# A change to a kernel

A Trainium2 kernel in raw Bass. Each change is traced through the code before it is run; then its result is given, and at the end why.

## The inputs

From the reference program:

~~~python
D_MODEL = 1024
BATCH = 1
SEQ = 512
DEPTH = 2
N_MIXERS = 2
N_SSM_LAYERS = (DEPTH + 1) // 2
N_ATT_LAYERS = DEPTH // 2
SSM_WIDTH = D_MODEL // 2
SSM_CH = 16
SSM_GROUPS = SSM_WIDTH // SSM_CH
SSM_STATE = 64
DT_MIN, DT_MAX = 1e-3, 1e-1
HEAD_DIM = 64
N_HEADS = D_MODEL // HEAD_DIM
N_KV_HEADS = N_HEADS // 4
KV_GROUP = N_HEADS // N_KV_HEADS
IDX_HEADS = max(4, D_MODEL // 128)
IDX_DIM = 64
TOPK_MAX = 256
Q_BLOCK = 128
ROPE_THETA = 10000.0
ATT_SPLITS = (N_HEADS * HEAD_DIM, N_KV_HEADS * HEAD_DIM, N_KV_HEADS * HEAD_DIM,
              IDX_HEADS * IDX_DIM, IDX_DIM, IDX_HEADS)
ATT_IN_COLS = sum(ATT_SPLITS)
D_FF = 4 * D_MODEL
NORM_EPS = 1e-6
DEPTH_2 = 1
GRID_W = 64
CTX_LEN = 256
A_HEADS = 8
A_KV_HEADS = 2
A_GROUP = A_HEADS // A_KV_HEADS
A_WIDTH = A_HEADS * HEAD_DIM
B_HEADS = 4
B_V_DIM = 2 * HEAD_DIM
B_WIDTH = B_HEADS * B_V_DIM
N_BRANCH = 2
A_Q_COLS = A_HEADS * HEAD_DIM
A_KV_COLS = A_KV_HEADS * HEAD_DIM
B_QK_COLS = B_HEADS * 2 * HEAD_DIM
def setup_inputs(seed=0):
    out = dict(first_inputs(seed))
    for name, value in second_inputs(seed + 1).items():
        if name != "x":
            out[name + "_2"] = value
    return out
def setup_inputs(seed=0):
    import zlib
    import numpy as np
    out = dict(_drawn_inputs(seed))
    spreads = {}
    factors = {'ssm_lam_re': 8.0,
     'ctx_2': 5.786,
     'b_ada_2': 4.837,
     'norm_attn_2': 8.0,
     'q_norm_a_2': 8.0,
     'k_norm_a_2': 8.0,
     'q_norm_b_2': 8.0,
     'k_norm_b_2': 8.0,
     'lambda_q1_2': 8.0,
     'lambda_k1_2': 8.0,
     'lambda_q2_2': 8.0,
     'lambda_k2_2': 8.0,
     'subln_b_2': 8.0,
     'norm_mlp_2': 4.029,
     'router_b_2': 8.0,
     'b_gate_2': 8.0,
     'b_up_2': 8.0,
     'b_down_2': 46.318}
    for name, (base, spread) in spreads.items():
        noise = np.random.default_rng([zlib.crc32(name.encode()), seed]).standard_normal(out[name].shape)
        drawn = base * np.exp(spread * noise) if base else spread * noise
        out[name] = __import__('jax').numpy.asarray(drawn.astype(out[name].dtype))
    for name, factor in factors.items():
        out[name] = (out[name] * factor).astype(out[name].dtype)
    return out
~~~

## The kernel

This version passes the check below. Parts that the changes do not touch are left out, as marked.

~~~python
from contextlib import ExitStack
import numpy as np
import concourse.bass as bass
from concourse import mybir
F32 = mybir.dt.float32
F32R = mybir.dt.float32r
I32 = mybir.dt.int32
U32 = mybir.dt.uint32
ALU = mybir.AluOpType
ACT = mybir.ActivationFunctionType
AX = mybir.AxisListType
P = 128
D = 1024
DT = D // P
S = 512
ST = S // P
CTX = 256
CT = CTX // P
NB = 512
NSLOT = 3
CHUNK = 8 * NB
# ... lines 22 to 26 left out
HD = 64
NH = 16
NKV = 4
IH = 8
TOPK = 128
EPS = 1e-6
AH = 8
BH = 4
KEYS = S + CTX
KT2 = KEYS // P
# ... lines 37 to 39 left out
NK = 4
# ... lines 41 to 82 left out
        self.sem, self.n = sem, 0
# ... lines 84 to 105 left out
class Kernel:
# ... lines 107 to 112 left out
        def sb_both(name, width, parts=1):
# ... lines 114 to 120 left out
        operand, (self.operand_r,) = sb_both("operand", DT * KEYS + 2 * D)
        self.operand = operand[:, :]
        self.turned = operand[:, 0:DT * KEYS].rearrange("p (k s) -> p k s", k=DT)
# ... lines 124 to 126 left out
        self.arena, self.arena_r = sb_both("arena", 9 * CHUNK, 9)
        self.ring = self.arena[:, 0:NSLOT * CHUNK].rearrange("p (n c) -> p n c", n=NSLOT)
        self.work = self.arena[:, (NSLOT + 1) * CHUNK:9 * CHUNK]
        self.small, (self.small_r,) = sb_both("small", 2304)
# ... lines 131 to 138 left out
        self.turned_flat = self.turned.rearrange("p k s -> p (k s)")
# ... lines 140 to 143 left out
        self.psum = ctx.enter_context(nc.psum_tensor("banks", [P, 8, NB], F32))
        self.loaded = [self.sem(f"weights_in_slot{i}") for i in range(NSLOT)]
    def sem(self, name):
        self.stage_sems.append(self.nc.alloc_semaphore(name=name))
        return self.stage_sems[-1]
    def col(self, name, i=0, n=None):
        at, width = COLS[name]
        return self.cols[:, at + i:at + (i + n if n else width)]
    def cst(self, name):
        at, width = CONST[name]
        return self.const[:, at:at + width]
# ... lines 155 to 166 left out
        at = slice((m % 2) * PIECE, (m % 2 + 1) * PIECE)
# ... lines 168 to 179 left out
    def parts(self, n, m, tiles):
# ... lines 181 to 202 left out
def norm_turned(k, tag, src, tiles, at, scale, shift=None, split=False, ahead=None):
    nc = k.nc
    rows = k.work[:, 16384:16384 + ST * D].rearrange("p (t d) -> p t d", t=ST)
# ... lines 206 to 209 left out
    with nc.Block() as block:
        @block.scalar
        def _(act):
# ... lines 213 to 218 left out
            for d in range(DT if split else 0):
                act.wait_ge(transposed, d + 1)
                nc.scalar.activation(k.x_high[:, d, :], k.psum[:, d, :], ACT.Identity,
                                     scale=scale[:, d:d + 1]).then_inc(placed_act, 1)
            for d in range(1, 1 if split else DT, 2):
                act.wait_ge(transposed, d + 1)
                nc.scalar.activation(k.turned[:, d, at:at + n], k.psum[:, d, 0:n], ACT.Identity,
                                     scale=scale[:, d:d + 1],
                                     bias=shift[:, d:d + 1] if shift is not None else 0.0)
# ... lines 228 to 257 left out
                    i = nc.tensor.transpose(k.psum[:, d, t * P:(t + 1) * P], rows[:, t, d * P:(d + 1) * P], k.cst("ident"))
# ... lines 259 to 261 left out
def project_residual(k, tag, chunk0, chunks, lhs, row, normed):
# ... lines 263 to 268 left out
    row_in, high, low, used, product, squares, mean_ready, root_ready, rstd_ready, scaled, added = (k.sem(f"{tag}_{n}") for n in names)
    pieces = 2 * chunks
    banks = lambda t: k.psum[:, 2 * t:2 * t + 2, :].rearrange("p b s -> p (b s)")
# ... lines 272 to 350 left out
    high, low, used, product, clipped, squared = (k.sem(f"{tag}_{n}") for n in names)
# ... lines 352 to 404 left out
def ssm_parameters(k):
# ... lines 406 to 417 left out
    with nc.Block() as block:
# ... lines 419 to 487 left out
        def _(pe):
# ... lines 489 to 494 left out
            for part in range(2):
                pe.wait_ge(bbar_ready, part + 1)
                flat = bbar[:, part].rearrange("p j c -> p (j c)")
                for i in range(WT):
                    t = nc.tensor.transpose(k.psum[:, 4 + part, i * P:(i + 1) * P], flat[:, i * P:(i + 1) * P], k.cst("ident"))
# ... lines 500 to 573 left out
def ssm_scan(k):
# ... lines 575 to 587 left out
    with nc.Block() as block:
# ... lines 589 to 619 left out
        def _(pool):
            for s in range(NJ + 2):
                if s < NJ:
                    re, im = input_bufs(s)
                    _, _, z_in, spare = bufs(s)
# ... lines 625 to 631 left out
                    nc.gpsimd.tensor_tensor(z_in, z_in, spare, ALU.subtract).then_inc(zin_im, 1)
# ... lines 633 to 639 left out
        def _(dve):
            V = nc.vector
            for s in range(NJ + 2):
                if s < NJ:
                    re, im = input_bufs(s)
                    z_in, spare, _, _ = bufs(s)
# ... lines 646 to 649 left out
                    V.tensor_tensor(spare, sin[:, s, :], im, ALU.mult).then_inc(in_dve, 1)
                    dve.wait_ge(in_dve, s + 1)
                    V.tensor_tensor(z_in, z_in, spare, ALU.add).then_inc(zin_re, 1)
# ... lines 653 to 671 left out
def ssm_gate(k):
    nc = k.nc
    y, z, gate, gated = (k.work[:, 2048 * i:2048 * (i + 1)].rearrange("p (n s) -> p n s", n=WT) for i in range(4))
    summed, gelu, product, opened = (k.sem(f"ssm_{n}") for n in ("summed", "gelu", "glu_product", "glu_opened"))
# ... lines 676 to 708 left out
HUGE = 3e38
# ... lines 710 to 724 left out
def attention_project(k, a):
# ... lines 726 to 728 left out
    units = [(c, t) for c in range(5) for t in range(ST)]
    tiles = {0: 4, 1: 4, 2: NKV, 3: 4, 4: 1}
    place = {0: ("q", 0), 1: ("q", 4), 2: ("k", 0), 3: ("qi", 0), 4: ("ki", 0)}
    names = ("high", "low", "used", "product", "staged", "turned", "placed", "rope")
    high, low, used, product, staged, turned, placed, chain = (k.sem(f"att_{n}") for n in names)
# ... lines 734 to 736 left out
        slot, at = (first + m // 2) % NSLOT, slice((m % 2) * PIECE, (m % 2 + 1) * PIECE) if m < 8 else slice(0, DT * 72)
        return k.ring[:, slot, at], k.arena_r[slot][:, at], k.arena_r[NSLOT][:, (m % 2) * PIECE:(m % 2) * PIECE + at.stop - at.start]
    with nc.Block() as block:
# ... lines 740 to 745 left out
        def _(pe):
            def turn(n):
                c, t = units[n]
                pe.wait_ge(staged, n + 1)
                if n >= 2:
                    pe.wait_ge(placed, n - 1)
                for f in range(tiles[c]):
                    i = nc.tensor.transpose(k.psum[:, 4 + n % 2, f * P:(f + 1) * P],
                                            a["staged"][:, n % 2, f * P:(f + 1) * P], k.cst("ident"))
                i.then_inc(turned, 1)
# ... lines 756 to 785 left out
        def _(act):
            def split_high(m):
                chunk = first + m // 2
                act.wait_ge(k.loaded[chunk % NSLOT], 16 * (chunk // NSLOT + 1))
# ... lines 790 to 792 left out
                nc.scalar.activation(w_high, raw, ACT.Copy).then_inc(high, 1)
            split_high(1)
            for n, (c, t) in enumerate(units):
# ... lines 796 to 799 left out
                act.wait_ge(turned, n + 1)
                m = tiles[c]
                nc.scalar.activation(a[name][:, f0:f0 + m, t * P:(t + 1) * P],
                                     k.psum[:, 4 + n % 2, 0:m * P].rearrange("p (f s) -> p f s", f=m), ACT.Copy,
                                     scale=HD ** -0.5 if name == "q" else 1.0).then_inc(placed, 1)
        @block.vector
        def _(dve):
# ... lines 807 to 827 left out
            for n, (c, t) in enumerate(units):
# ... lines 829 to 834 left out
                if n >= 2:
                    dve.wait_ge(turned, n - 1)
# ... lines 837 to 852 left out
def attention_select(k, a):
    nc = k.nc
    units = [(i, h) for i in range(1, ST) for h in range(IH)]
    relu = k.turned_flat[:, 0:2048].rearrange("p (b s) -> p b s", b=4)
    score = k.turned_flat[:, 2048:2048 + 3 * S].rearrange("p (t s) -> p t s", t=3)
    best = k.small[:, 0:24].rearrange("p (t c) -> p t c", t=3)
    product, clipped, summed, causal, chain = (k.sem(f"idx_{n}") for n in ("product", "clipped", "summed", "causal", "chain"))
    with nc.Block() as block:
        @block.tensor
        def _(pe):
            for n, (i, h) in enumerate(units):
                r, keys = HD * (h % 2), (i + 1) * P
                if n >= 4:
                    pe.wait_ge(clipped, n - 3)
                nc.tensor.matmul(k.psum[:, n % 4, 0:keys], a["qi"][r:r + HD, h // 2, i * P:(i + 1) * P],
                                 a["ki"][r:r + HD, 0, 0:keys], start=True, stop=True).then_inc(product, 1)
        @block.scalar
        def _(act):
            for n, (i, h) in enumerate(units):
# ... lines 872 to 877 left out
        def _(pool):
            nc.gpsimd.memset(a["bias"][:, 0, 0:P], 0.0).then_inc(causal, 1)
            pool.wait_ge(causal, 1)
            nc.gpsimd.affine_select(out=a["bias"][:, 0, 0:P], in_=a["bias"][:, 0, 0:P], pattern=[[-1, P]],
                                    compare_op=ALU.is_ge, fill=NEG, base=0, channel_multiplier=1).then_inc(causal, 1)
            for i in range(1, ST):
                pool.wait_ge(summed, IH * i)
                own = score[:, i - 1, i * P:(i + 1) * P]
# ... lines 886 to 888 left out
        def _(dve):
            own, V = Count(chain), nc.vector
            for i in range(1, ST):
                keys = (i + 1) * P
                for h in range(IH):
                    n = (i - 1) * IH + h
                    s = score[:, i - 1, 0:keys]
                    dve.wait_ge(clipped, n + 1)
                    w = a["wi"][:, i, h:h + 1]
                    if h == 0:
                        j = V.tensor_scalar(s, relu[:, n % 4, 0:keys], w, None, ALU.mult)
                    else:
                        dve.wait_ge(summed, n)
                        j = V.scalar_tensor_tensor(out=s, in0=relu[:, n % 4, 0:keys], scalar=w, in1=s,
                                                   op0=ALU.mult, op1=ALU.add)
                    j.then_inc(summed, 1)
            dve.wait_ge(causal, 1 + ST)
            later = range(1, ST)
            s = {i: score[:, i - 1, 0:(i + 1) * P] for i in later}
            found, taken = {}, {}
            for r in range(TOPK // 8):
                for i in later:
                    if r:
                        dve.wait_ge(own.sem, taken[i])
                    found[i] = own.by(V.max(best[:, i - 1, :], s[i]))
                for i in later:
                    dve.wait_ge(own.sem, found[i])
                    taken[i] = own.by(V.match_replace(s[i], best[:, i - 1, :], s[i], TAKEN))
            for i in later:
                dve.wait_ge(own.sem, taken[i])
                V.tensor_scalar(a["bias"][:, i, 0:(i + 1) * P], s[i], TAKEN, NEG, ALU.not_equal, ALU.mult)
# ... lines 920 to 1016 stand in the diff
    b = {}
    def take(name, at, tiles, width):
        b[name] = w[:, at:at + tiles * width].rearrange("p (f s) -> p f s", f=tiles)
        return at + tiles * width
    at = take("qa", 0, 4, S)
    at = take("ka", at, 2, KEYS)
    at = take("qb", at, BH, S)
    at = take("kb", at, BH, KEYS)
    at = take("va", at, KT2, P)
    at = take("vb", at, KT2, BH * P)
    b["free"] = w[:, at:16384]
    at = take("ya", 16384, 4, S)
    at = take("yb", at, BH, S)
    return b
@stage
def modulation(k):
    nc = k.nc
    m = k.mod[:, :].rearrange("p (m d w) -> p m d w", m=N_MOD, w=2)
    scale = k.affine[:, :].rearrange("p (n d) -> p n d", n=6)
    diag = k.work[:, 0:2 * D].rearrange("p (g d) -> p g d", g=2)
    chain, prods, sums, exps, diags, rows = (k.sem(f"mod_{n}") for n in ("chain", "prods", "sums", "exps", "diags", "rows"))
    lam_prod, lam_exp = k.stat[:, 0:2], k.stat[:, 2:4]
    context = k.work[:, 2 * D:2 * D + CT * D].rearrange("p (t d) -> p t d", t=CT)
    context_in = k.sem("context_in")
    with nc.Block() as block:
        @block.sync
        def _(sp):
            sp.dma_start(context, k.io["ctx"].rearrange("(t p) d -> p t d", p=P)).then_inc(context_in, 16)
            sp.dma_start(k.head_gains, k.io["rows"][8, 0:4 * HD].partition_broadcast(P)).then_inc(context_in, 16)
            sp.wait_ge(context_in, 32)
        @block.vector
        def _(dve):
# ... lines 1049 to 1052 left out
            for g, mod in enumerate((2, 5)):
                for d in range(DT):
                    V.tensor_scalar(diag[:, g, d * P:(d + 1) * P], k.cst("ident"), m[:, mod, d, 0:1], None,
                                    ALU.mult).then_inc(diags, 1)
            for n, (base, sh, sc, w) in enumerate((("norm_attn", 0, 1, 0), ("norm_attn", 0, 1, 1), ("norm_mlp", 3, 4, 0))):
                V.tensor_copy(scale[:, 2 * n + 1], m[:, sh, :, w])
                own.then_wait(dve, V.tensor_scalar(scale[:, 2 * n], m[:, sc, :, w], 1.0, None, ALU.add))
                own.then_wait(dve, V.tensor_tensor(scale[:, 2 * n], scale[:, 2 * n], k.col(base), ALU.mult))
# ... lines 1061 to 1063 left out
            for n in range(4):
                dve.wait_ge(rows, n + 1)
                V.tensor_copy(k.gate_rows[:, n * NB:(n + 1) * NB], k.psum[:, n, :])
        @block.tensor
        def _(pe):
            pe.wait_ge(prods, 1)
            nc.tensor.matmul(k.psum[:, 4, 0:2], k.cst("ones"), lam_prod, start=True, stop=True).then_inc(sums, 1)
            for g in range(2):
                for half in range(2):
                    pe.wait_ge(diags, DT * g + 4 * half + 4)
                    nc.tensor.matmul(k.psum[:, 2 * g + half, :], k.cst("ones"), diag[:, g, half * NB:(half + 1) * NB],
                                     start=True, stop=True).then_inc(rows, 1)
        @block.scalar
        def _(act):
            act.wait_ge(sums, 1)
            nc.scalar.activation(lam_exp, k.psum[:, 4, 0:2], ACT.Exp).then_inc(exps, 1)
    return context
@stage
def blend_project(k, b):
    nc = k.nc
    first = FIRST["qa"]
    units = ([("qa", t) for t in range(ST)] + [("kva", t) for t in range(ST + CT)] + [("qb", t) for t in range(ST)]
# ... lines 1086 to 1090 left out
    free = b["free"][:, 0:3584].rearrange("p (n c) -> p n c", n=7)
# ... lines 1092 to 1097 left out
    small = late[:, 2, 0:96].rearrange("p (n c) -> p n c", c=8)
# ... lines 1099 to 1102 left out
    product, copied, squared, meaned, rooted, staged_s, turned, placed, chain, v_copied = (k.sem(f"blend_{n}") for n in names)
# ... lines 1104 to 1106 left out
    with nc.Block() as block:
# ... lines 1108 to 1113 left out
        def _(pe):
            for n in range(len(units) + 2):
# ... lines 1116 to 1126 left out
                if 0 <= m < M:
                    c, t = units[m]
                    pe.wait_ge(staged_s, m + 1)
                    if m >= 2:
                        pe.wait_ge(placed, m - 1)
# ... lines 1132 to 1134 left out
                    i.then_inc(turned, 1)
        @block.scalar
        def _(act):
            for n in range(len(units) + 3):
                if n < len(units):
# ... lines 1140 to 1142 left out
                    if c == "vb":
                        nc.scalar.activation(b["vb"][:, t, :], ps, ACT.Copy).then_inc(copied, 1)
                    else:
# ... lines 1146 to 1148 left out
                        nc.scalar.activation(raw[n % 2][:, 0:wd], ps[:, 0:wd], ACT.Copy).then_inc(copied, 1)
# ... lines 1150 to 1155 left out
                if 0 <= m < M:
                    c, t = units[m]
                    tiles = 2 if c == "kva" else 4
                    act.wait_ge(turned, m + 1)
                    dst = b["ka" if c == "kva" else c]
                    nc.scalar.activation(dst[:, :, token0(t):token0(t) + P],
                                         k.psum[:, 4 + m % 2, 0:tiles * P].rearrange("p (f s) -> p f s", f=tiles),
                                         ACT.Copy, scale=HD ** -0.5 if c[0] == "q" else 1.0).then_inc(placed, 1)
        @block.vector
        def _(dve):
# ... lines 1166 to 1168 left out
            for m in range(M + 1):
                if m < M:
                    c, t = units[m]
                    heads = 2 if c == "kva" else 8
                    dve.wait_ge(squared, m + 1)
                    own.then_wait(dve, V.tensor_reduce(ssq[m % 2][:, 0:heads], heads_of(squares[m % 2], heads), AX.X, ALU.add))
# ... lines 1175 to 1179 left out
                c, t = units[n]
# ... lines 1181 to 1184 left out
                own.then_wait(dve, V.reciprocal(r, root[n % 2][:, 0:heads]))
# ... lines 1186 to 1189 left out
                if c == "kva":
                    V.tensor_copy(b["va"][:, t, :], raw[n % 2][:, P:2 * P])
                if n >= 2:
                    dve.wait_ge(turned, n - 1)
# ... lines 1194 to 1200 left out
                else:
                    own.then_wait(dve, V.tensor_tensor(y, y, gain, ALU.mult))
                    yp = y.rearrange("p h (c two) -> p h c two", two=2)
                    a1 = heads_of(m1, heads).rearrange("p h (c two) -> p h c two", two=2)
                    a2 = heads_of(m2, heads).rearrange("p h (c two) -> p h c two", two=2)
                    op = o.rearrange("p h (c two) -> p h c two", two=2)
                    half = [P, heads, HD // 2]
                    cos = rope[:, 0, t, :].unsqueeze(1).broadcast_to(half)
                    sin = rope[:, 1, t, :].unsqueeze(1).broadcast_to(half)
                    V.tensor_tensor(a1[:, :, :, 0], yp[:, :, :, 0], cos, ALU.mult)
                    V.tensor_tensor(a1[:, :, :, 1], yp[:, :, :, 1], cos, ALU.mult)
                    V.tensor_tensor(a2[:, :, :, 0], yp[:, :, :, 1], sin, ALU.mult)
                    own.then_wait(dve, V.tensor_tensor(a2[:, :, :, 1], yp[:, :, :, 0], sin, ALU.mult))
                    V.tensor_tensor(op[:, :, :, 0], a1[:, :, :, 0], a2[:, :, :, 0], ALU.subtract)
                    j = V.tensor_tensor(op[:, :, :, 1], a1[:, :, :, 1], a2[:, :, :, 1], ALU.add)
                    if c == "kva":
                        own.then_wait(dve, j)
                    else:
                        j.then_inc(staged_s, 1)
                if c == "kva":
                    V.tensor_copy(out[:, 0:4 * HD].rearrange("p (h b c) -> p h b c", b=2, c=HD),
                                  y.unsqueeze(2).broadcast_to([P, 2, 2, HD])).then_inc(staged_s, 1)
# ... lines 1223 to 1309 stand in the diff
    units = [(i, h) for i in range(ST) for h in range(BH)]
    N = len(units)
    prob = [x.rearrange("p (m s) -> p m s", m=2) for x in (b["free"][:, 0:2 * KEYS], b["free"][:, 2 * KEYS:4 * KEYS],
                                                           k.small[:, 0:2 * KEYS])]
    prob_t = b["free"][:, 4 * KEYS:5 * KEYS]
    flat = k.psum.rearrange("p b s -> p (b s)")
    scores = lambda m: flat[:, 2 * NB * m:2 * NB * m + KEYS]
    turned_bank = flat[:, 4 * NB:4 * NB + KEYS]
    top, total, inv = (k.stat[:, 8 * j:8 * j + 8] for j in range(3))
    names = ("score", "topped", "exp", "inverse", "weight", "scaled", "mixed", "turned", "placed", "product", "kept")
    (score, topped, exped, inverse, weight, scaled, mixed, turned, placed, product,
     kept) = (k.sem(f"branch_b_{n}") for n in names)
    def at(x, n, m):
        j = (2 * n + m) % 8
        return x[:, j:j + 1]
    with nc.Block() as block:
        @block.tensor
        def _(pe):
            for n in range(N + 3):
                if n < N:
                    i, h = units[n]
                    for m in range(2):
                        if n >= 1:
                            pe.wait_ge(exped, 2 * n - 1 + m)
                        for lo, hi in ((0, S), (S, KEYS)):
                            j = nc.tensor.matmul(scores(m)[:, lo:hi], b["qb"][HD * m:HD * (m + 1), h, i * P:(i + 1) * P],
                                                 b["kb"][HD * m:HD * (m + 1), h, lo:hi], start=True, stop=True)
                        j.then_inc(score, 1)
                m = n - 2
                if 0 <= m < N:
                    pe.wait_ge(mixed, m + 1)
                    if m >= 1:
                        pe.wait_ge(placed, m)
                    for t in range(KT2):
                        j = nc.tensor.transpose(turned_bank[:, t * P:(t + 1) * P], prob[m % 3][:, 0, t * P:(t + 1) * P],
                                                k.cst("ident"))
                    j.then_inc(turned, 1)
                m = n - 3
                if 0 <= m < N:
                    i, h = units[m]
                    pe.wait_ge(placed, m + 1)
                    if m >= 2:
                        pe.wait_ge(kept, m - 1)
                    for t in range(KT2):
                        j = nc.tensor.matmul(k.psum[:, 6 + m % 2, 0:P], b["vb"][:, t, h * P:(h + 1) * P],
                                             prob_t[:, t * P:(t + 1) * P], start=(t == 0), stop=(t == KT2 - 1))
                    j.then_inc(product, 1)
        @block.vector
        def _(dve):
            V = nc.vector
            for n in range(N + 3):
                if n < N:
                    for m in range(2):
                        dve.wait_ge(score, 2 * n + m + 1)
                        V.tensor_reduce(at(top, n, m), scores(m), AX.X, ALU.max, negate=True).then_inc(topped, 1)
                u = n - 1
                if 0 <= u < N:
                    for m in range(2):
                        dve.wait_ge(exped, 2 * u + m + 1)
                        V.reciprocal(at(inv, u, m), at(total, u, m)).then_inc(inverse, 1)
                    dve.wait_ge(inverse, 2 * u + 2)
                    V.tensor_tensor(at(inv, u, 1), at(inv, u, 1), k.neg_lam, ALU.mult).then_inc(weight, 1)
                    dve.wait_ge(weight, u + 1)
                    dve.wait_ge(scaled, u + 1)
                    V.scalar_tensor_tensor(out=prob[u % 3][:, 0, :], in0=prob[u % 3][:, 1, :], scalar=at(inv, u, 1),
                                           in1=prob[u % 3][:, 0, :], op0=ALU.mult, op1=ALU.add).then_inc(mixed, 1)
                u = n - 3
                if u >= 0:
                    i, h = units[u]
                    dve.wait_ge(product, u + 1)
                    V.tensor_copy(b["yb"][:, h, i * P:(i + 1) * P], k.psum[:, 6 + u % 2, 0:P]).then_inc(kept, 1)
        @block.scalar
        def _(act):
            for n in range(N + 2):
                if n < N:
                    for m in range(2):
                        act.wait_ge(topped, 2 * n + m + 1)
                        if n >= 3:
                            act.wait_ge(turned, n - 2)
                        nc.scalar.activation(prob[n % 3][:, m, :], scores(m), ACT.Exp, bias=at(top, n, m),
                                             accum_out=at(total, n, m)).then_inc(exped, 1)
                m = n - 2
                if m >= 0:
                    act.wait_ge(turned, m + 1)
                    if m >= 1:
                        act.wait_ge(product, m)
                    nc.scalar.activation(prob_t, turned_bank, ACT.Copy).then_inc(placed, 1)
        @block.gpsimd
        def _(pool):
            for n in range(N):
                pool.wait_ge(inverse, 2 * n + 1)
                nc.gpsimd.tensor_scalar(prob[n % 3][:, 0, :], prob[n % 3][:, 0, :], at(inv, n, 0), 1.0,
                                        ALU.mult, ALU.mult).then_inc(scaled, 1)
@stage
def blend_subnorm(k, b):
# ... lines 1405 to 1407 left out
    squared, summed, meaned, rooted, chain = (k.sem(f"subln_{n}") for n in ("squared", "summed", "meaned", "rooted", "chain"))
    with nc.Block() as block:
# ... lines 1410 to 1417 left out
        def _(pe):
            for h in range(BH):
                pe.wait_ge(squared, h + 1)
                nc.tensor.matmul(k.psum[:, h, :], k.cst("ones"), sq[:, h], start=True, stop=True).then_inc(summed, 1)
        @block.vector
        def _(dve):
# ... lines 1424 to 1428 left out
            for h in range(BH):
                dve.wait_ge(rooted, h + 1)
                own.then_wait(dve, V.reciprocal(sq[:, h], sq[:, h]))
# ... lines 1432 to 1434 left out
def blend_merge(k, b):
    nc = k.nc
    first = FIRST["ga"]
    tiles = lambda x, n: x.rearrange("p (f s) -> p f s", f=n)
# ... lines 1439 to 1443 left out
    (high, low, x_high_ready, x_low_ready, y_high_ready, y_low_ready, used, gate_product, product, opened, gated,
     added) = (k.sem(f"merge_{n}") for n in names)
# ... lines 1446 to 1450 left out
        slot, at = chunk_of(m) % NSLOT, slice(PIECE, 2 * PIECE) if m % 3 == 1 else slice(0, PIECE)
        return k.ring[:, slot, at], k.arena_r[slot][:, at], k.arena_r[NSLOT][:, (m % 2) * PIECE:(m % 2 + 1) * PIECE]
    with nc.Block() as block:
# ... lines 1454 to 1490 left out
        def _(act):
            def split_high(m):
                act.wait_ge(k.loaded[chunk_of(m) % NSLOT], 16 * (chunk_of(m) // NSLOT + 1))
# ... lines 1494 to 1496 left out
                nc.scalar.activation(w_high, raw, ACT.Copy).then_inc(high, 1)
            split_high(0)
            for d in range(DT):
                nc.scalar.activation(x_high[:, d, :], k.turned[:, d, 0:S], ACT.Copy).then_inc(x_high_ready, 1)
            split_high(1)
            act.wait_ge(x_low_ready, DT)
            for d in range(DT):
                nc.scalar.activation(y_high[:, d, :], y[:, d, :], ACT.Copy).then_inc(y_high_ready, 1)
# ... lines 1505 to 1514 left out
        def _(dve):
# ... lines 1516 to 1521 left out
            for d in range(DT):
                dve.wait_ge(x_high_ready, d + 1)
                V.tensor_tensor(x_low[:, d, :], k.turned[:, d, 0:S], x_high[:, d, :].bitcast(F32), ALU.subtract).then_inc(x_low_ready, 1)
# ... lines 1525 to 1557 left out
    at = 2 * CHUNK
# ... lines 1559 to 1582 left out
    for name, rows in (("tokens_dram", S), ("routed", PAD_ROWS + P)):
# ... lines 1584 to 1593 left out
def route(k, e):
    nc = k.nc
    rows = [k.work[:, 11264 + D * t:11264 + D * (t + 1)] for t in range(3)] + [k.gate_rows[:, 0:D]]
    free = k.work[:, 8192:11264]
    NA = ST * NK
# ... lines 1599 to 1611 left out
    spare = take(NA * NE).rearrange("p (a e) -> p a e", a=NA)
# ... lines 1613 to 1615 left out
    total, top = take(ST), take(ST)
# ... lines 1617 to 1681 left out
            nc.tensor.transpose(k.psum[:, 4, 0:P], listed, k.cst("ident")).then_inc(list_turned, 1)
# ... lines 1683 to 1844 left out
            nc.tensor.transpose(k.psum[:, 0, 0:P], k.cst("ident"), k.cst("ident")).then_inc(used, 1)
# ... lines 1846 to 1975 left out
def combine(k, e, stored):
    nc = k.nc
    rows = k.arena[:, 0:ST * NK * D].rearrange("p (t n d) -> p t n d", t=ST, n=NK)
# ... lines 1979 to 1983 left out
    diagonals, product, partial, summed, gated, added = (k.sem(f"combine_{n}") for n in names)
# ... lines 1985 to 2019 left out
                    V.tensor_scalar(diag[:, 2 * t + n, :], k.cst("ident"), w(t, n), None, ALU.mult).then_inc(diagonals, 1)
# ... lines 2021 to 2038 left out
def shape_constants():
    out = np.zeros((P, NCONST), np.float32)
    def put(name, a):
        at, width = CONST[name]
# ... lines 2043 to 2049 left out
    inv = np.power(np.float32(10000.0), -np.arange(half, dtype=np.float32) * np.float32(2.0) / np.float32(HD)).astype(np.float32)
    ang = (pos[:, None] * inv[None, :]).astype(np.float32)
    tiles = lambda a: a.reshape(ST, P, -1).transpose(1, 0, 2)
    put("rope1", np.stack([tiles(np.cos(ang.astype(np.float64))), tiles(np.sin(ang.astype(np.float64)))], 1))
    pairs, grid_w = HD // 4, 64
    row, col = np.repeat(np.arange(S // grid_w), grid_w), np.tile(np.arange(grid_w), S // grid_w)
    inv = (np.float32(1.0) / np.power(np.float32(10000.0), np.arange(pairs, dtype=np.float32) / np.float32(pairs))).astype(np.float32)
# ... lines 2057 to 2067 left out
def lay_out(inp):
# ... lines 2069 to 2071 left out
        at, width = COLS[name]
# ... lines 2073 to 2099 left out
        at = FIRST[name]
# ... lines 2101 to 2126 left out
    rows = np.zeros((12, D), np.float32)
# ... lines 2128 to 2151 left out
        gains, row = k.col("gains"), k.io["rows"]
# ... lines 2153 to 2200 left out
~~~

## The check

Each version is built for the chip and then run in the instruction-level simulator with its race detector on. The run must end, and the outputs must be finite and agree with the reference within bounds. A version can fail by a data race, a semaphore race, a deadlock, NaN or inf, wrong values, a read of memory that it has not written, or a refusal by the build. The simulator fills memory that was never written with NaN and refuses most reads of bytes that still belong to an earlier tile.

## Change 1, to the kernel above

~~~diff
--- before.py
+++ after.py
@@ -920,97 +920,117 @@
 @stage
 def attention_heads(k, a):
     nc = k.nc
-    units = [(i, h) for i in range(ST) for h in range(NH)]
+    units = [(i, g) for i in range(ST) for g in range(NH // 2)]
     N = len(units)
-    flat = k.turned_flat
-    minus = flat[:, 0:1024].rearrange("p (b s) -> p b s", b=2)
-    prob = flat[:, 1024:2560].rearrange("p (b s) -> p b s", b=3)
-    prob_t = flat[:, 2560:3584].rearrange("p (b s) -> p b s", b=2)
+    minus = k.operand[:, 0:2048].rearrange("p (b s) -> p b s", b=4)
+    prob = k.operand[:, 2048:5120].rearrange("p (b s) -> p b s", b=6)
+    prob_t = k.operand[:, 5120:7168].rearrange("p (b s) -> p b s", b=4)
     top, total, inv = (k.stat[:, 8 * j:8 * j + 8] for j in range(3))
-    names = ("score", "masked", "exp", "inverse", "scaled", "turned", "placed", "product", "kept")
-    score, masked, exped, inverse, scaled, turned, placed, product, kept = (k.sem(f"heads_{n}") for n in names)
+    names = ("score", "masked", "exp", "inverse", "scaled", "turned", "placed_even", "placed_odd", "product", "kept")
+    score, masked, exped, inverse, scaled, turned, placed_even, placed_odd, product, kept = (k.sem(f"heads_{n}") for n in names)
+    def at(x, n, e):
+        j = (2 * n + e) % 8
+        return x[:, j:j + 1]
     with nc.Block() as block:
         @block.tensor
         def _(pe):
             for n in range(N + 3):
                 if n < N:
-                    i, h = units[n]
-                    r, keys = HD * (h % 2), (i + 1) * P
+                    i, g = units[n]
+                    keys = (i + 1) * P
                     if n >= 2:
-                        pe.wait_ge(masked, n - 1)
-                    nc.tensor.matmul(k.psum[:, n % 2, 0:keys], a["q"][r:r + HD, h // 2, i * P:(i + 1) * P],
-                                     a["k"][r:r + HD, h // 4, 0:keys], start=True, stop=True).then_inc(score, 1)
+                        pe.wait_ge(masked, 2 * (n - 1))
+                    for e in range(2):
+                        rows = slice(HD * e, HD * (e + 1))
+                        nc.tensor.matmul(k.psum[:, 2 * (n % 2) + e, 0:keys], a["q"][rows, g, i * P:(i + 1) * P],
+                                         a["k"][rows, g // 2, 0:keys], start=True, stop=True).then_inc(score, 1)
                 m = n - 2
                 if 0 <= m < N:
-                    i, h = units[m]
-                    pe.wait_ge(scaled, m + 1)
-                    if m >= 2:
-                        pe.wait_ge(placed, m - 1)
-                    for b in range(i + 1):
-                        j = nc.tensor.transpose(k.psum[:, 2 + m % 2, b * P:(b + 1) * P],
-                                                prob[:, m % 3, b * P:(b + 1) * P], k.cst("ident"))
-                    j.then_inc(turned, 1)
+                    i, g = units[m]
+                    for e in range(2):
+                        pe.wait_ge(scaled, 2 * m + e + 1)
+                        if m >= 1:
+                            pe.wait_ge(placed_odd if e else placed_even, m)
+                        for b in range(i + 1):
+                            j = nc.tensor.transpose(k.psum[:, 4 + e, b * P:(b + 1) * P],
+                                                    prob[:, 2 * (m % 3) + e, b * P:(b + 1) * P], k.cst("ident"))
+                        j.then_inc(turned, 1)
                 m = n - 3
                 if 0 <= m < N:
-                    i, h = units[m]
-                    r, pair = HD * (h % 2), m // 2
-                    pe.wait_ge(placed, m + 1)
-                    if h % 2 == 0 and pair >= 2:
-                        pe.wait_ge(kept, pair - 1)
+                    i, g = units[m]
+                    pe.wait_ge(placed_even, m + 1)
+                    pe.wait_ge(placed_odd, m + 1)
+                    if m >= 2:
+                        pe.wait_ge(kept, m - 1)
                     for b in range(i + 1):
-                        j = nc.tensor.matmul(k.psum[r:r + HD, 4 + pair % 2, 0:P],
-                                             a["v"][:, b, (h // 4) * HD:(h // 4 + 1) * HD],
-                                             prob_t[:, m % 2, b * P:(b + 1) * P], start=(b == 0), stop=(b == i),
-                                             tile_position=(0, r))
+                        for e in range(2):
+                            j = nc.tensor.matmul(k.psum[HD * e:HD * (e + 1), 6 + m % 2, 0:P],
+                                                 a["v"][:, b, (g // 2) * HD:(g // 2 + 1) * HD],
+                                                 prob_t[:, 2 * (m % 2) + e, b * P:(b + 1) * P], start=(b == 0), stop=(b == i),
+                                                 tile_position=(0, HD * e))
                     j.then_inc(product, 1)
         @block.vector
         def _(dve):
             V = nc.vector
-            for n in range(N + 5):
+            for n in range(N + 4):
+                m = n - 1
+                if 0 <= m < N:
+                    for e in range(2):
+                        dve.wait_ge(exped, 2 * m + e + 1)
+                        V.reciprocal(at(inv, m, e), at(total, m, e)).then_inc(inverse, 1)
                 if n < N:
-                    i, h = units[n]
+                    i, g = units[n]
                     keys = (i + 1) * P
-                    dve.wait_ge(score, n + 1)
-                    if n >= 2:
-                        dve.wait_ge(exped, n - 1)
-                    V.tensor_tensor_reduce(minus[:, n % 2, 0:keys], k.psum[:, n % 2, 0:keys], a["bias"][:, i, 0:keys],
-                                           -1.0, HUGE, ALU.add, ALU.min, top[:, n % 8:n % 8 + 1]).then_inc(masked, 1)
-                if 1 <= n <= N:
-                    m = n - 1
-                    dve.wait_ge(exped, m + 1)
-                    V.reciprocal(inv[:, m % 8:m % 8 + 1], total[:, m % 8:m % 8 + 1]).then_inc(inverse, 1)
+                    for e in range(2):
+                        dve.wait_ge(score, 2 * n + e + 1)
+                        if n >= 2:
+                            dve.wait_ge(exped, 2 * (n - 2) + e + 1)
+                        V.tensor_tensor_reduce(minus[:, 2 * (n % 2) + e, 0:keys], k.psum[:, 2 * (n % 2) + e, 0:keys],
+                                               a["bias"][:, i, 0:keys], -1.0, HUGE, ALU.add, ALU.min,
+                                               at(top, n, e)).then_inc(masked, 1)
+                m = n - 2
+                if 0 <= m < N:
+                    i, g = units[m]
+                    keys = (i + 1) * P
+                    dve.wait_ge(turned, 2 * m + 2)
+                    if m >= 2:
+                        dve.wait_ge(product, m - 1)
+                    V.tensor_copy(prob_t[:, 2 * (m % 2) + 1, 0:keys], k.psum[:, 5, 0:keys]).then_inc(placed_odd, 1)
                 m = n - 4
-                if 0 <= m < N and m % 2 == 1:
-                    i, h = units[m]
+                if 0 <= m < N:
+                    i, g = units[m]
                     dve.wait_ge(product, m + 1)
-                    V.tensor_copy(a["out"][:, h // 2, i * P:(i + 1) * P], k.psum[:, 4 + (m // 2) % 2, 0:P]).then_inc(kept, 1)
+                    V.tensor_copy(a["out"][:, g, i * P:(i + 1) * P], k.psum[:, 6 + m % 2, 0:P]).then_inc(kept, 1)
         @block.scalar
         def _(act):
             for n in range(N + 2):
                 if n < N:
-                    i, h = units[n]
+                    i, g = units[n]
                     keys = (i + 1) * P
-                    act.wait_ge(masked, n + 1)
-                    if n >= 3:
-                        act.wait_ge(turned, n - 2)
-                    nc.scalar.activation(prob[:, n % 3, 0:keys], minus[:, n % 2, 0:keys], ACT.Exp,
-                                         bias=top[:, n % 8:n % 8 + 1], scale=-1.0,
-                                         accum_out=total[:, n % 8:n % 8 + 1]).then_inc(exped, 1)
+                    for e in range(2):
+                        act.wait_ge(masked, 2 * n + e + 1)
+                        if n >= 3:
+                            act.wait_ge(turned, 2 * (n - 3) + e + 1)
+                        if n >= 4:
+                            act.wait_ge(inverse, 2 * (n - 4) + e + 1)
+                        nc.scalar.activation(prob[:, 2 * (n % 3) + e, 0:keys], minus[:, 2 * (n % 2) + e, 0:keys], ACT.Exp,
+                                             bias=at(top, n, e), scale=-1.0, accum_out=at(total, n, e)).then_inc(exped, 1)
                 m = n - 2
                 if m >= 0:
-                    i, h = units[m]
+                    i, g = units[m]
                     keys = (i + 1) * P
-                    act.wait_ge(turned, m + 1)
+                    act.wait_ge(turned, 2 * m + 1)
                     if m >= 2:
                         act.wait_ge(product, m - 1)
-                    nc.scalar.activation(prob_t[:, m % 2, 0:keys], k.psum[:, 2 + m % 2, 0:keys],
-                                         ACT.Copy).then_inc(placed, 1)
+                    nc.scalar.activation(prob_t[:, 2 * (m % 2), 0:keys], k.psum[:, 4, 0:keys],
+                                         ACT.Copy).then_inc(placed_even, 1)
         @block.gpsimd
         def _(pool):
-            for n, (i, h) in enumerate(units):
-                pool.wait_ge(inverse, n + 1)
-                p = prob[:, n % 3, 0:(i + 1) * P]
-                nc.gpsimd.tensor_scalar(p, p, inv[:, n % 8:n % 8 + 1], 1.0, ALU.mult, ALU.mult).then_inc(scaled, 1)
+            for n, (i, g) in enumerate(units):
+                for e in range(2):
+                    pool.wait_ge(inverse, 2 * n + e + 1)
+                    p = prob[:, 2 * (n % 3) + e, 0:(i + 1) * P]
+                    nc.gpsimd.tensor_scalar(p, p, at(inv, n, e), 1.0, ALU.mult, ALU.mult).then_inc(scaled, 1)
     return lambda ki: a["out"][:, ki, :]
 def blend_layout(k):
     w = k.work
@@ -1223,87 +1243,111 @@
 @stage
 def blend_heads_a(k, b):
     nc = k.nc
-    units = [(i, h) for i in range(ST) for h in range(AH)]
+    units = [(i, g) for i in range(ST) for g in range(AH // 2)]
     N = len(units)
-    prob = b["free"][:, 0:3 * KEYS].rearrange("p (n s) -> p n s", n=3)
-    prob_t = b["free"][:, 3 * KEYS:5 * KEYS].rearrange("p (n s) -> p n s", n=2)
+    spare = k.arena[:, NSLOT * CHUNK:(NSLOT + 1) * CHUNK]
+    two = lambda x: x.rearrange("p (e s) -> p e s", e=2)
+    prob = [two(x) for x in (spare[:, 0:2 * KEYS], spare[:, 2048:2048 + 2 * KEYS], b["free"][:, 0:2 * KEYS])]
+    prob_t = [two(x) for x in (b["free"][:, 2 * KEYS:4 * KEYS], k.small[:, 0:2 * KEYS])]
     flat = k.psum.rearrange("p b s -> p (b s)")
-    scores = lambda n: flat[:, 2 * NB * (n % 2):2 * NB * (n % 2) + KEYS]
-    turned_bank = flat[:, 4 * NB:4 * NB + KEYS]
+    scores = lambda n, e: flat[:, KEYS * (2 * (n % 2) + e):KEYS * (2 * (n % 2) + e + 1)]
+    turned_bank = flat[:, 6 * NB:6 * NB + KEYS]
+    out = lambda m: flat[:, 6 * NB + KEYS + P * (m % 2):6 * NB + KEYS + P * (m % 2 + 1)]
+    parts = ((0, 0, S), (1, 0, CTX), (1, CTX, KEYS), (0, S, KEYS))
     top, total, inv = (k.stat[:, 8 * j:8 * j + 8] for j in range(3))
-    names = ("score", "topped", "exp", "inverse", "scaled", "turned", "placed", "product", "kept")
-    score, topped, exped, inverse, scaled, turned, placed, product, kept = (k.sem(f"branch_a_{n}") for n in names)
+    names = ("score", "topped", "exp", "inverse", "scaled", "turned", "placed_even", "placed_odd", "product", "kept")
+    (score, topped, exped, inverse, scaled, turned, placed_even, placed_odd, product,
+     kept) = (k.sem(f"branch_a_{n}") for n in names)
+    def at(x, n, e):
+        j = (2 * n + e) % 8
+        return x[:, j:j + 1]
     with nc.Block() as block:
         @block.tensor
         def _(pe):
+            def turn(m, e):
+                pe.wait_ge(scaled, 2 * m + e + 1)
+                if e:
+                    pe.wait_ge(placed_even, m + 1)
+                elif m >= 1:
+                    pe.wait_ge(placed_odd, m)
+                for t in range(KT2):
+                    j = nc.tensor.transpose(turned_bank[:, t * P:(t + 1) * P], prob[m % 3][:, e, t * P:(t + 1) * P], k.cst("ident"))
+                j.then_inc(turned, 1)
             for n in range(N + 3):
+                if 0 <= n - 2 < N:
+                    turn(n - 2, 0)
                 if n < N:
-                    i, h = units[n]
-                    r = HD * (h % 2)
+                    i, g = units[n]
                     if n >= 2:
-                        pe.wait_ge(exped, n - 1)
-                    for lo, hi in ((0, S), (S, KEYS)):
-                        j = nc.tensor.matmul(scores(n)[:, lo:hi], b["qa"][r:r + HD, h // 2, i * P:(i + 1) * P],
-                                             b["ka"][r:r + HD, h // 4, lo:hi], start=True, stop=True)
+                        pe.wait_ge(exped, 2 * (n - 1))
+                    for e, lo, hi in parts:
+                        rows = slice(HD * e, HD * (e + 1))
+                        j = nc.tensor.matmul(scores(n, e)[:, lo:hi], b["qa"][rows, g, i * P:(i + 1) * P],
+                                             b["ka"][rows, g // 2, lo:hi], start=True, stop=True)
                     j.then_inc(score, 1)
-                m = n - 2
-                if 0 <= m < N:
-                    pe.wait_ge(scaled, m + 1)
-                    if m >= 1:
-                        pe.wait_ge(placed, m)
-                    for t in range(KT2):
-                        j = nc.tensor.transpose(turned_bank[:, t * P:(t + 1) * P], prob[:, m % 3, t * P:(t + 1) * P],
-                                                k.cst("ident"))
-                    j.then_inc(turned, 1)
+                if 0 <= n - 2 < N:
+                    turn(n - 2, 1)
                 m = n - 3
                 if 0 <= m < N:
-                    i, h = units[m]
-                    r, pair = HD * (h % 2), m // 2
-                    pe.wait_ge(placed, m + 1)
-                    if h % 2 == 0 and pair >= 2:
-                        pe.wait_ge(kept, pair - 1)
+                    i, g = units[m]
+                    pe.wait_ge(placed_odd, m + 1)
+                    if m >= 2:
+                        pe.wait_ge(kept, m - 1)
                     for t in range(KT2):
-                        j = nc.tensor.matmul(k.psum[r:r + HD, 6 + pair % 2, 0:P], b["va"][:, t, (h // 4) * HD:(h // 4 + 1) * HD],
-                                             prob_t[:, m % 2, t * P:(t + 1) * P], start=(t == 0), stop=(t == KT2 - 1),
-                                             tile_position=(0, r))
+                        for e in range(2):
+                            j = nc.tensor.matmul(out(m)[HD * e:HD * (e + 1), :], b["va"][:, t, (g // 2) * HD:(g // 2 + 1) * HD],
+                                                 prob_t[m % 2][:, e, t * P:(t + 1) * P], start=(t == 0), stop=(t == KT2 - 1),
+                                                 tile_position=(0, HD * e))
                     j.then_inc(product, 1)
         @block.vector
         def _(dve):
             V = nc.vector
             for n in range(N + 4):
+                m = n - 1
+                if 0 <= m < N:
+                    for e in range(2):
+                        dve.wait_ge(exped, 2 * m + e + 1)
+                        V.reciprocal(at(inv, m, e), at(total, m, e)).then_inc(inverse, 1)
                 if n < N:
                     dve.wait_ge(score, n + 1)
-                    V.tensor_reduce(top[:, n % 8:n % 8 + 1], scores(n), AX.X, ALU.max, negate=True).then_inc(topped, 1)
-                if 1 <= n <= N:
-                    m = n - 1
-                    dve.wait_ge(exped, m + 1)
-                    V.reciprocal(inv[:, m % 8:m % 8 + 1], total[:, m % 8:m % 8 + 1]).then_inc(inverse, 1)
+                    for e in range(2):
+                        V.tensor_reduce(at(top, n, e), scores(n, e), AX.X, ALU.max, negate=True).then_inc(topped, 1)
+                m = n - 2
+                if 0 <= m < N:
+                    dve.wait_ge(turned, 2 * m + 2)
+                    if m >= 2:
+                        dve.wait_ge(product, m - 1)
+                    V.tensor_copy(prob_t[m % 2][:, 1, :], turned_bank).then_inc(placed_odd, 1)
                 m = n - 4
-                if 0 <= m < N and m % 2 == 1:
-                    i, h = units[m]
+                if 0 <= m < N:
+                    i, g = units[m]
                     dve.wait_ge(product, m + 1)
-                    V.tensor_copy(b["ya"][:, h // 2, i * P:(i + 1) * P], k.psum[:, 6 + (m // 2) % 2, 0:P]).then_inc(kept, 1)
+                    V.tensor_copy(b["ya"][:, g, i * P:(i + 1) * P], out(m)).then_inc(kept, 1)
         @block.scalar
         def _(act):
             for n in range(N + 2):
                 if n < N:
-                    act.wait_ge(topped, n + 1)
-                    if n >= 3:
-                        act.wait_ge(turned, n - 2)
-                    nc.scalar.activation(prob[:, n % 3, :], scores(n), ACT.Exp, bias=top[:, n % 8:n % 8 + 1],
-                                         accum_out=total[:, n % 8:n % 8 + 1]).then_inc(exped, 1)
+                    for e in range(2):
+                        act.wait_ge(topped, 2 * n + e + 1)
+                        if n >= 3:
+                            act.wait_ge(turned, 2 * (n - 3) + e + 1)
+                        if n >= 4:
+                            act.wait_ge(inverse, 2 * (n - 4) + e + 1)
+                        nc.scalar.activation(prob[n % 3][:, e, :], scores(n, e), ACT.Exp, bias=at(top, n, e),
+                                             accum_out=at(total, n, e)).then_inc(exped, 1)
                 m = n - 2
                 if m >= 0:
-                    act.wait_ge(turned, m + 1)
+                    act.wait_ge(turned, 2 * m + 1)
                     if m >= 2:
                         act.wait_ge(product, m - 1)
-                    nc.scalar.activation(prob_t[:, m % 2, :], turned_bank, ACT.Copy).then_inc(placed, 1)
+                    nc.scalar.activation(prob_t[m % 2][:, 0, :], turned_bank, ACT.Copy).then_inc(placed_even, 1)
         @block.gpsimd
         def _(pool):
             for n in range(N):
-                pool.wait_ge(inverse, n + 1)
-                nc.gpsimd.tensor_scalar(prob[:, n % 3, :], prob[:, n % 3, :], inv[:, n % 8:n % 8 + 1], 1.0,
-                                        ALU.mult, ALU.mult).then_inc(scaled, 1)
+                for e in range(2):
+                    pool.wait_ge(inverse, 2 * n + e + 1)
+                    nc.gpsimd.tensor_scalar(prob[n % 3][:, e, :], prob[n % 3][:, e, :], at(inv, n, e), 1.0,
+                                            ALU.mult, ALU.mult).then_inc(scaled, 1)
 @stage
 def blend_heads_b(k, b):
     nc = k.nc
~~~

### Trace

1. Inventory, in diff order.
 - `attention_heads`: units become head pairs (4 × 8 = 32). `minus`, `prob` and `prob_t` move to `k.operand` columns 0:2048, 2048:5120 and 5120:7168. Scores use banks 0-3, transposes 4-5, products 6-7. `placed` splits into `placed_even` and `placed_odd`, and `at()` picks a stat column.
 - In its engine loops, all counts double except placed, product and kept. DVE takes the odd copy. ACT gains an `inverse` wait.
 - `blend_heads_a`: pairs (4 × 4 = 16). `prob` lies in arena slot 3 and `free`, `prob_t` in `free` and `small`. Scores are packed 768 apart, `turned_bank` starts at column 3072, and `out(m)` at 3840 + 128·(m%2).
 - Its loops: `turn(m, e)` runs twice per trip through one transpose region, scores sit between the two, and DVE copies odd and kept results.

2. Space. `operand` is 8·768 + 2048 = 8192 columns wide, so 7168 fits. What lives in columns 6144:8192 is in lines left out. `work` is 20480 wide. The takes give qa 2048, ka 3584, qb 5632, kb 8704, va 9472, vb 12544, so `free` is 3840 columns. The new use ends at 4·768 = 3072. `spare` is 4096 wide and its use ends at 2048 + 1536 = 3584. `small` is 2304 wide and 1536 are used. All fit, and each scratch slot is written by its exp or copy before it is read.

3. Head mapping. Old `h // 4` with h = 2g + e is g // 2, and the old row base HD·(h%2) is HD·e. The output tile h // 2 is g. The indices agree in both stages.

4. `attention_heads`, PE against DVE on scores. Does unit 2 overwrite unread scores? `pe.wait_ge(masked, 2 * (n - 1))` at n=2 asks for 2, which is both reductions of unit 0. At n=31 it asks for 60, unit 29 complete. DVE reads bank 2·(n%2) while PE fills the next one, a different bank.

5. The `attention_heads` transposes. For unit m, bank 4 is rewritten only once `placed_even` reaches m, and bank 5 once `placed_odd` reaches m. ACT reads bank 4 after `turned` 2m+1, and the odd transposes then go to bank 5. DVE reads bank 5 after 2m+2. Product m goes to bank 6 + m%2 after `kept` ≥ m-1, so unit m-2 has been evacuated. Its two column halves are in different quadrants, so the start of one does not clear the other's written-bits. No bank is shared between engines without a wait here.

6. Stat columns. Slot (2n+e)%8 repeats after four units. `total` is guarded by `inverse` ≥ 2(n-4)+e+1. `inv` of unit m is written after exp m, which waited for `turned` of unit m-3, hence for earlier scaling. `top` n is written after exp n-1 in both stages. `prob` slot n%3 waits for `turned` of n-3, and `prob_t` slot m%2 for product m-2. These close.

7. Can the first stage deadlock? Trip n of PE needs scaling of n-2 (DVE trip n-1), placements of n-3 (DVE and ACT trip n-1) and kept n-5 (DVE trip n-1). DVE trip n-1 needs scores n-1 and transposes n-3, both from PE trip n-1. Dependencies step backwards, and the last product 31 is consumed by DVE trip 35 of range(36).

8. Deadlock in `blend_heads_a`. `turn(m,1)` waits for `placed_even` m+1, and ACT makes that copy after exp m+2. Exp m+2 needs the scores of m+2, issued between the two turns in the same PE trip. Those scores wait only for exps of m. No cycle. The tail m=15 is reached by PE (range 19), ACT (range 18) and DVE (range 20).

9. `blend_heads_a` score banks. For even n, e=0 is columns 0:768 and e=1 is 768:1536, so both touch bank 1. `parts` writes bank 0, bank 1 upper half, bank 2, bank 1 lower half. Every matmul is a complete group with `start=True, stop=True`, so clearing bits costs no partial sum. Do two row tiles hit bank 1 together? The e=1 write to bank 2 lies between them on the same row tile as the first, so that first write has finished streaming; its drain could come close, which stays a smaller doubt. Odd n uses banks 3-5 the same way. ACT and DVE read only the other three banks while PE writes, since unit n waits for both exps of n-2.

10. Banks 6 and 7. `turned_bank` is columns 3072:3840, bank 6 whole and bank 7 columns 0:256. `out(0)` is 3840:3968 and `out(1)` 3968:4096, bank 7 columns 256:384 and 384:512. The old code had products alone in banks 6 and 7 and transposes in 4 and 5. Are the accesses to bank 7 ordered between engines?

11. PE trip n=3. `turn(1,0)`, scores 3, `turn(1,1)` (raises `turned` to 4), then the product of unit 0 after `placed_odd` ≥ 1: twelve matmuls into bank 7. DVE trip 3, m=1, waits for `turned` ≥ 4 and, as m<2, for nothing on `product`. It then runs `V.tensor_copy(prob_t[m % 2][:, 1, :], turned_bank)`, reading bank 7 on all partitions. Nothing holds PE's product 0 until that copy ends, nor the copy until product 0 ends.

12. Middle trip, n=10: PE issues `turn(8,1)`, then product 7. DVE's copy of unit 8 waits for `turned` 18 and `product` 7, which is product 6 done, not product 7. The same overlap recurs. At n=17, the copy of 15 needs `product` 14 while product 14 (the fifteenth) is being issued.

13. A second pair: DVE's `V.tensor_copy(b["ya"]..., out(m))` at trip n reads bank 7 for unit n-4. PE's next `turn(n-1, 0)` asks only for `scaled` and `placed_odd` n-1, whose copy precedes the kept copy in DVE's order. So transposes can write bank 7 columns 0:256 during that read.

14. Does disjointness of columns excuse this? The Trainium skill on PSUM says collisions are judged per bank and 32-partition quadrant, that disjoint columns of one bank still collide between a TensorE write and a VectorE read, and that the hardware does not arbitrate. Both accesses cover all four quadrants, so the rule is broken. By bytes alone no overlap exists, and values would come out right if only bytes were compared.

15. Weighing. Slots, counts, indices and progress hold in both stages. The fault is bank 7, shared in `blend_heads_a` by transposes and products, with PE writing it while DVE reads it from trip 3 on. The expected failure is a PSUM bank conflict. The remaining doubt is whether disjoint columns of one bank are reported.

Verdict before the run: it fails with a data race (chance of passing: 33 in 100).

### Result

The version failed with a data race.

~~~text
PsumBankConflict: PSUM bank conflict (core 0): PE WRITE(banks) and the earlier PE WRITE(banks) both use PSUM bank 1, partitions 0-31, and nothing orders them: the earlier instruction is PE instruction #5071 and engine PE is only synchronized with PE instructions through #5069. PSUM collision: two Tensor Engine matmuls from different row tiles (stationary operands at SBUF partitions 64 and 0, tiling mode 64x128) write the same PSUM bank quadrant (partitions 0-127 and 0-127) without ordering. The PE array runs different row tiles of one tiling mode concurrently; on trn2 this is NRT error 1004 (PSUM_COLLISION) at 4 or more fp32 columns per matmul and silently wrong sums at 1-2 columns.
Prior Instruction I-10912 :  PE Matmult out=[dt.float32@banks_set+768:[[4096, 128], [1, 256]]] in=[dt.float32@arena_set+2377728:[[36864, 64], [1, 256]], dt.float32@arena_set+2375680:[[36864, 64], [1, 128]]] start_tensor_calc=True stop_tensor_calc=True tile_size=(64, 128) tile_position=(64, 0) 
Current Instruction I-10914 :  PE Matmult out=[dt.float32@banks_set+512:[[4096, 128], [1, 256]]] in=[dt.float32@arena_set+18944:[[36864, 64], [1, 256]], dt.float32@arena_set+16384:[[36864, 64], [1, 128]]] start_tensor_calc=True stop_tensor_calc=True tile_size=(64, 128) tile_position=(0, 0)  update:S[branch_a_score]++1
~~~

## Trying a fix

Both writes are PE score matmuls in `blend_heads_a`. The earlier, I-10912, uses row tile (64, 0) at column 768; the current, I-10914, uses row tile (0, 0) at column 512. Both lie in bank 1. Packing scores 768 apart makes `(1, 0, CTX)` and `(0, S, KEYS)` share it; odd units share bank 4. The bank 2 matmul between them supplies no wait, so PE needs a completion wait on row tile 1 before the last part. The regions fill all eight banks, so ordering keeps the layout. Two same-cause slips need mending: ACT's even exp can read bank 1 while DVE reduces the odd head, and bank 7, found by steps 10 to 14, needs its transposes, copies, products and evacuations serialized.

~~~diff
--- before.py
+++ after.py
@@ -1256,7 +1256,7 @@
     parts = ((0, 0, S), (1, 0, CTX), (1, CTX, KEYS), (0, S, KEYS))
     top, total, inv = (k.stat[:, 8 * j:8 * j + 8] for j in range(3))
-    names = ("score", "topped", "exp", "inverse", "scaled", "turned", "placed_even", "placed_odd", "product", "kept")
+    names = ("score", "topped", "exp", "inverse", "scaled", "turned", "placed_even", "placed_odd", "product", "kept", "crossed")
     (score, topped, exped, inverse, scaled, turned, placed_even, placed_odd, product,
-     kept) = (k.sem(f"branch_a_{n}") for n in names)
+     kept, crossed) = (k.sem(f"branch_a_{n}") for n in names)
     def at(x, n, e):
         j = (2 * n + e) % 8
@@ -1271,4 +1271,6 @@
                 elif m >= 1:
                     pe.wait_ge(placed_odd, m)
+                    if m >= 2:
+                        pe.wait_ge(kept, m - 1)
                 for t in range(KT2):
                     j = nc.tensor.transpose(turned_bank[:, t * P:(t + 1) * P], prob[m % 3][:, e, t * P:(t + 1) * P], k.cst("ident"))
@@ -1283,6 +1285,10 @@
                     for e, lo, hi in parts:
                         rows = slice(HD * e, HD * (e + 1))
+                        if (e, lo) == (0, S):
+                            pe.wait_ge(crossed, n + 1)
                         j = nc.tensor.matmul(scores(n, e)[:, lo:hi], b["qa"][rows, g, i * P:(i + 1) * P],
                                              b["ka"][rows, g // 2, lo:hi], start=True, stop=True)
+                        if (e, lo) == (1, CTX):
+                            j.then_inc(crossed, 1)
                     j.then_inc(score, 1)
                 if 0 <= n - 2 < N:
@@ -1291,7 +1297,7 @@
                 if 0 <= m < N:
                     i, g = units[m]
-                    pe.wait_ge(placed_odd, m + 1)
-                    if m >= 2:
-                        pe.wait_ge(kept, m - 1)
+                    pe.wait_ge(placed_odd, min(m + 2, N))
+                    if m >= 1:
+                        pe.wait_ge(kept, m)
                     for t in range(KT2):
                         for e in range(2):
@@ -1309,4 +1315,9 @@
                         dve.wait_ge(exped, 2 * m + e + 1)
                         V.reciprocal(at(inv, m, e), at(total, m, e)).then_inc(inverse, 1)
+                m = n - 4
+                if 0 <= m < N:
+                    i, g = units[m]
+                    dve.wait_ge(product, m + 1)
+                    V.tensor_copy(b["ya"][:, g, i * P:(i + 1) * P], out(m)).then_inc(kept, 1)
                 if n < N:
                     dve.wait_ge(score, n + 1)
@@ -1319,9 +1330,4 @@
                         dve.wait_ge(product, m - 1)
                     V.tensor_copy(prob_t[m % 2][:, 1, :], turned_bank).then_inc(placed_odd, 1)
-                m = n - 4
-                if 0 <= m < N:
-                    i, g = units[m]
-                    dve.wait_ge(product, m + 1)
-                    V.tensor_copy(b["ya"][:, g, i * P:(i + 1) * P], out(m)).then_inc(kept, 1)
         @block.scalar
         def _(act):
@@ -1329,5 +1335,5 @@
                 if n < N:
                     for e in range(2):
-                        act.wait_ge(topped, 2 * n + e + 1)
+                        act.wait_ge(topped, 2 * n + 2)
                         if n >= 3:
                             act.wait_ge(turned, 2 * (n - 3) + e + 1)
~~~

`crossed` separates the row tiles. Product m now follows the odd copy of m+1 and evacuation of m-1; the next even turn follows evacuation too. Moving `kept` ahead of DVE's score wait avoids a cycle: product n-4 depends only on DVE trip n-1 or earlier. The tail count is capped at N. ACT waits for both reductions. Space is unchanged, with one more semaphore. The main risk is a hidden fault in left-out stages or the semaphore total. Chance of passing: 84 in 100.

The patched version passed the check.

The run confirms that the patched version passes the simulator's check; it was not run on a chip. `crossed` cures the reported pair by ordering the two row tiles. The bank 7 waits and the ACT wait on both reductions were not tested alone, so the run does not prove the need for each; it rests on the rule for two engines in one bank and quadrant. The patch gives up overlaps that shared a bank, among them those of product m with odd copy m+1 and with the evacuation of m-1, of an even transpose with an evacuation, and of the even exp with the odd reduction.

## Why change 1 failed

The deciding rule is in the message and in the Trainium skill's PSUM page: different row tiles of one tiling mode run concurrently and may not write one bank and quadrant together, so software must order them. Disjoint columns and issue order do not excuse it.

Before the change, `scores(n)` held one head at a stride of two whole banks, so each unit's score matmuls used one row tile. Reuse of its banks waited for that unit's exp.

The page measured error 1004 for such row-tile pairs at 4 or more columns, so harm on a chip is likely. This exact pair, with a matmul between, is not run there.

The trace in hindsight. The forecast of failure was right, but by another cause: steps 11 to 15 rested it on PE against DVE in bank 7, while the message names two PE writes in bank 1.

Step 9 found the pair, then set it aside with "so that first write has finished streaming". A matmul between the two on the earlier write's row tile gives row tile 0 no ordering, and the write must have ended, not only the streaming. The pair set aside there as a "smaller doubt" was the reported one.

Step 9 also compared PE with the readers, but not ACT with DVE, which could read bank 1 or 4 together.

The bank 7 overlaps of steps 11 to 13 stand on recount, but the first run stopped before reporting any. Those steps left out two more in bank 7: product m against DVE's evacuation of m-1, and ACT's even copy against an evacuation, where both engines only read. Step 15 then called bank 7 the fault and so passed over banks 1 and 4. The patched version orders them, so its pass does not show what the check would have said of them.

To carry over. When PSUM regions are packed at a stride that is not a whole number of banks, list the banks of each region, the row tile of each matmul writing them and every engine reading them. Two row tiles of one tiling mode in one bank and quadrant need a real ordering, which issue order and a matmul between them do not give; two engines there need one too, even when both only read.
